# A change to a kernel

A Trainium2 kernel in Tile. Each change is traced through the code before it is run; then its result is given, and at the end why.

## The inputs

From the reference program:

~~~python
D_MODEL = 2048
BATCH = 1
SEQ = 256
DEPTH = 2
N_HEADS = 16
HEAD_DIM = 128
N_KV_HEADS = 4
Q_GROUP = N_HEADS // N_KV_HEADS
ATT_WIDTH = N_HEADS * HEAD_DIM
KV_WIDTH = N_KV_HEADS * HEAD_DIM
MOBA_BLOCK = 256
MOBA_TOPK = 3
Q_CHUNK = 128
SWA_WINDOW = 128
SWA_BLOCK = 128
NUM_BUCKETS = 32
MAX_DISTANCE = 128
D_FF = 5504
CONV_WIDTH = 3
N_A_LAYERS = DEPTH // 2
N_B_LAYERS = DEPTH - N_A_LAYERS
ALPHA = (2.0 * DEPTH) ** 0.25
BETA = (8.0 * DEPTH) ** -0.25
LN_EPS = 1e-5
NEG = -1e30
kernel_name = "yoco_moba_swa_convffn_deepnorm"
_drawn_inputs = setup_inputs
def setup_inputs(seed: int = 0) -> dict:
    key = jax.random.key(seed)
    ks = jax.random.split(key, 16)
    f32 = jnp.float32
    nrm = lambda k, shape, s: jax.random.normal(k, shape, f32) * s
    x = nrm(ks[0], (BATCH, SEQ, D_MODEL), 1.0)
    rel_bias = nrm(ks[1], (NUM_BUCKETS, N_HEADS), 0.5)
    qkv_scale = jnp.concatenate([jnp.ones((2 * ATT_WIDTH,), f32), jnp.full((ATT_WIDTH,), BETA, f32)])
    moba_w_qkv = nrm(ks[2], (N_A_LAYERS, D_MODEL, 3 * ATT_WIDTH), D_MODEL ** -0.5) * qkv_scale
    moba_w_o = nrm(ks[3], (N_A_LAYERS, ATT_WIDTH, D_MODEL), BETA * ATT_WIDTH ** -0.5)
    kv_scale = jnp.concatenate([jnp.ones((KV_WIDTH,), f32), jnp.full((KV_WIDTH,), BETA, f32)])
    swa_w_kv = nrm(ks[4], (D_MODEL, 2 * KV_WIDTH), D_MODEL ** -0.5) * kv_scale
    swa_w_q = nrm(ks[5], (N_B_LAYERS, D_MODEL, ATT_WIDTH), D_MODEL ** -0.5)
    swa_sinks = nrm(ks[6], (N_B_LAYERS, N_HEADS), 1.0)
    swa_w_o = nrm(ks[7], (N_B_LAYERS, ATT_WIDTH, D_MODEL), BETA * ATT_WIDTH ** -0.5)
    ffn_w_up = nrm(ks[8], (DEPTH, D_MODEL, 2 * D_FF), D_MODEL ** -0.5)
    ffn_conv_w = nrm(ks[9], (DEPTH, CONV_WIDTH, 2 * D_FF), CONV_WIDTH ** -0.5)
    ffn_conv_b = nrm(ks[10], (DEPTH, 2 * D_FF), 0.01)
    ffn_w_down = nrm(ks[11], (DEPTH, D_FF, D_MODEL), BETA * D_FF ** -0.5)
    ln_g = 1.0 + nrm(ks[12], (DEPTH, 2, D_MODEL), 0.02)
    ln_b = nrm(ks[13], (DEPTH, 2, D_MODEL), 0.02)
    return {"x": x, "rel_bias": rel_bias, "moba_w_qkv": moba_w_qkv, "moba_w_o": moba_w_o,
            "swa_w_kv": swa_w_kv, "swa_w_q": swa_w_q, "swa_sinks": swa_sinks, "swa_w_o": swa_w_o,
            "ffn_w_up": ffn_w_up, "ffn_conv_w": ffn_conv_w, "ffn_conv_b": ffn_conv_b,
            "ffn_w_down": ffn_w_down, "ln_g": ln_g, "ln_b": ln_b}
def setup_inputs(seed=0):
    import zlib
    import numpy as np
    out = dict(_drawn_inputs(seed))
    spreads = {}
    factors = {'swa_sinks': 25.728, 'ffn_conv_b': 8.0, 'rel_bias': 2.822, 'swa_w_q': 2.747}
    for name, (base, spread) in spreads.items():
        noise = np.random.default_rng([zlib.crc32(name.encode()), seed]).standard_normal(out[name].shape)
        drawn = base * np.exp(spread * noise) if base else spread * noise
        out[name] = __import__('jax').numpy.asarray(drawn.astype(out[name].dtype))
    for name, factor in factors.items():
        out[name] = (out[name] * factor).astype(out[name].dtype)
    return out
~~~

## The kernel

This version passes the check below. Parts that the changes do not touch are left out, as marked.

~~~python
import math
from contextlib import ExitStack
from itertools import cycle
import numpy as np
import concourse.bass as bass
import concourse.tile as tile
from concourse import mybir
from concourse.masks import make_identity
from concourse._compat import with_exitstack
F32 = mybir.dt.float32
F32R = mybir.dt.float32r
AF = mybir.ActivationFunctionType
ALU = mybir.AluOpType
AX = mybir.AxisListType
P = 128
T = 256
D = 2048
KB = D // P
NH = 16
KVH = 4
GRP = NH // KVH
DFF = 5504
FT = DFF // P
NCH = D // 512
NBUCKET = 32
MAXD = 128
SWA = 128
ALPHA = math.sqrt(2.0)
EPS = 1e-5
NEG = -1e30
SCALE = P ** -0.5
UL = 384
RAW_FIRST = 5
RAW_BUFS = 7
DMA_SCRATCH = 4096
HALF_BUFS = 4
AHEAD = HALF_BUFS - 1
HW = 1024
SHIFT = 8
PAD = 64
LINE = 8
SPARE = 4
WARM = 18
MEASURE = ((36, 38), (4, 3))
ENDING = 4
COLS = 2 * (((0, 4), (4, 8), (8, 12), (12, 16)),)
WINDOW_BLOCKS = 2 * (HALF_BUFS + SPARE)
WINDOW = WINDOW_BLOCKS // 2
OPENING = 4
TURNS = 12
TWO_ORDER = [(k, c) for k in range(12) for c in range(2)] + [(k, c) for c in range(2) for k in range(12, KB)]
QUADS = ((14, 12, 6, 6), (14, 12, 6, 0))
LEAD = ((4, 1), (4, 1))
TRAIL = (11, 4)
WO_LEAD = [(k, c) for c in range(2) for k in range(8, 12)] + [(k, 0) for k in range(12, 14)]
WO_MID = [(14, 0), (15, 0)]
WO_LAST = [(k, 1) for k in range(12, 16)]
S_EARLY = 8
S_DIRECT = 2
S_HELD = 2
SUM_AT = {3: 0, 1: 1, 2: 2, 4: 3}
TWO_QUADS = ((0, 1, 2, 4, 5, 6, 3), (5, 4, 0, 1, 2, 3))
SUMS_AHEAD = (0, 1)
SUMS_AT = {8: 0, 9: 1, 10: 2, 11: 3, 12: 4, 13: 5}
QUAD_LIST = [(l, n, j) for l in range(2) for n in range(4) for j in range(QUADS[l][n] // 2)]
DOWN_QUADS = [[q for q in QUAD_LIST if q[0] == l and q[1] < 2] for l in range(2)]
WO_QUADS = [[(l, 2, j) for j in range(QUADS[l][2] // 2)] for l in range(2)]
def quad_halves(l, n):
    if n >= 2:
        return wo_halves(QUADS[l][n])
    q = QUADS[l][n]
    plain = [(k, c) for c in range(2) for k in range(2 * q, FT)]
    two = lambda *b: ("w", *b, *(plain.pop(0) for _ in range(2 - len(b))))
    order = [two() for _ in range(LEAD[l][n])]
    tight = max(q - (len(plain) - (n * (WINDOW_BLOCKS + 2 * TRAIL[l]) or 6)) // 2, 0)
    for i, j in enumerate(j for j in TWO_QUADS[n] if 2 * j < q):
        for x in range(2):
            a, b = (4 * j + 2 * x, 0), (4 * j + 2 * x + 1, 0)
            sums = [("t", j, 2 * x), ("t", j, 2 * x + 1)]
            if i < tight - (0 if x else q // 2):
                order += [sums[0], two(a, b), sums[1]]
            else:
                order += [sums[0], two(a), sums[1], two(b)]
        order.append(two((4 * j + 1, 1), (4 * j + 3, 1)))
    return order + [two() for _ in range(len(plain) // 2)]
def wo_halves(q):
    halves = lambda bs: [("w", *bs[i:i + 2]) for i in range(0, len(bs), 2)]
    if q == 6:
        order = halves([(2 * p + 1, c) for c in range(2) for p in range(q)] + [(12, 0), (13, 0)])
        for i, j in enumerate((2, 0, 1)):
            t = [("t", j, x) for x in range(4)]
            order += t[:2] + halves([(4 * j, 0), (4 * j + 2, 0)]) + t[2:] + (halves(WO_MID) if i == 0 else [])
# ... lines 93 to 97 left out
    order = halves(WO_LEAD)
    sums, others = [("t", j, i) for j in range(len(q) // 2) for i in range(4)], halves(mid)
    while sums:
        order += [sums.pop(0)] + others[:1]
        others = others[1:]
    return order + others + halves(WO_LAST)
def raw_halves(l, n):
    return [h[1:] for h in quad_halves(l, n) if h[0] == "w"]
@with_exitstack
def trunk(ctx: ExitStack, tc: tile.TileContext, wst, wq, xT_in, x_in, relb, umask, sinks, conv_in, ln_g, ln_b, out):
    nc = tc.nc
    ctx.enter_context(tc.manual_schedule())
    const = ctx.enter_context(tc.tile_pool(name="const", bufs=1))
    stat = ctx.enter_context(tc.tile_pool(name="stat", bufs=4))
    big = ctx.enter_context(tc.tile_pool(name="big", bufs=1))
    wpool = ctx.enter_context(tc.tile_pool(name="wpool", bufs=RAW_BUFS))
    spool = ctx.enter_context(tc.tile_pool(name="spool", bufs=HALF_BUFS))
    psum = ctx.enter_context(tc.tile_pool(name="psum", bufs=4, space=bass.MemoryType.PSUM))
    dram = ctx.enter_context(tc.tile_pool(name="dram", bufs=1, space=bass.MemoryType.DRAM))
    gbp = ctx.enter_context(tc.tile_pool(name="gbp", bufs=1))
    tsum = {q: dram.tile([4, P, HW], F32, name=f"t{i}") for i, q in enumerate(QUAD_LIST)}
    source, used = [], iter(range(wst.shape[0]))
    def next_halves(width, shift=0):
        return [(wst[next(used)], shift) for _ in range(width * D // (P * HW))]
    def next_quads(l, n):
        return [(tsum[l, n, h[1]][h[2]] if h[0] == "t" else wst[next(used)], 0) for h in quad_halves(l, n)]
    for l, width in enumerate((D, KVH * P)):
        if QUADS[l][3]:
            source += next_halves(D // 2) + next_halves(D, SHIFT) + next_quads(l, 3) + next_halves(D, SHIFT)
        else:
            source += next_halves(width) + next_halves((2 * D, KVH * P + D)[l], SHIFT)
        source += next_quads(l, 2) + next_halves(D // 2) if QUADS[l][2] else next_halves(D)
        source += next_halves(2 * DFF, SHIFT) + next_quads(l, 0) + next_quads(l, 1)
    source, shifts = zip(*source)
# ... lines 132 to 135 left out
    def pieces(u):
        return (slice(0, HW // 2), slice(HW // 2, HW)) if u < RAW_FIRST else (slice(0, HW),)
    def load_weights(behind=None):
        u = todo["load"]
        if u < n_halves:
            raws[u] = wpool.tile([P, HW], F32, name="raw")
            for j, c in enumerate(pieces(u)):
                nc.sync.dma_start(raws[u][:, c], source[u][:, c])
                if behind:
                    behind(j)
            todo["load"] += 1
    def home(tile, j):
        return [tile[:, k:k + 2, :].rearrange("p a b -> p (a b)") for k in (4 * j, 4 * j + 2)]
    def high_upto(i, behind=None):
        while todo["high"] <= min(i, n_halves - 1):
# ... lines 151 to 153 left out
            else:
                wh = spool.tile([P, HW], F32R, name="wh")
                wl = spool.tile([P, HW + PAD], F32R, name="wl")[:, shifts[s]:shifts[s] + HW]
# ... lines 157 to 164 left out
    def low_piece(s, c):
        wh, wl = placed[s]
        nc.vector.tensor_tensor(out=wl[:, c], in0=raws[s][:, c], in1=wh[:, c].bitcast(F32), op=ALU.subtract)
    def split_upto(i, behind=None):
        while todo["low"] <= min(i, n_halves - 1):
            s = todo["low"]
            high_upto(s, behind)
            if len(pieces(s)) == 1:
                low_piece(s, slice(0, HW))
            placed.pop(s)
            raws.pop(s)
            load_weights()
            todo["low"] += 1
    slot = {"now": 0}
    before, behind, between_splits, ahead_of_splits = {}, {}, [], {}
    def at(n, f, *a, first=False):
        fs = before.setdefault(slot["now"] + n, [])
        fs.insert(0 if first else len(fs), (f, a))
    def soon(n, f, *a):
        ahead_of_splits.setdefault(slot["now"] + n, []).append((f, a))
    def pe_at(n, f, *a):
        behind.setdefault(slot["now"] + n, []).append((f, a))
    def run(agenda):
        for n in sorted(n for n in agenda if n <= slot["now"]):
            for f, a in agenda.pop(n):
                f(*a)
    def step():
        run(behind)
        slot["now"] += 1
# ... lines 194 to 207 left out
    big.tile([P, LINE], F32, name="gap")
    xT = big.tile([P, KB, 2 * T], F32R, name="xT")
    res = big.tile([P, 2, D], F32, name="res")
    st = big.tile([P, NH, 2 * T], F32R, name="st")
    def load_input():
        xc = res.rearrange("p t (a c) -> p (t a) c", c=T)
        def load_x(k, n=2, queue=nc.sync):
            queue.dma_start(xc[:, k:k + n], xT_in[:, k:k + n, :])
        def split_x(k, n=2):
            ks = slice(k, k + n)
            nc.scalar.activation(xT[:, ks, 0:T], xc[:, ks], AF.Copy)
            nc.vector.tensor_tensor(out=xT[:, ks, T:2 * T], in0=xc[:, ks], in1=xT[:, ks, 0:T].bitcast(F32),
                                    op=ALU.subtract)
# ... lines 221 to 237 left out
    def load_residual(t):
        nc.sync.dma_start(res[:, t, :], x_in[t * P:(t + 1) * P, :])
    for t in range(2):
        at(84 + 6 * t, load_residual, t)
    ident = const.tile([P, P], F32, name="ident")
    make_identity(nc, ident)
    warm = psum.tile([P, 512], F32, name="at")
    for _ in range(WARM):
        nc.tensor.transpose(warm[:, 0:P], ident, ident)
    few = const.tile([P, 56], F32, name="few")
# ... lines 248 to 253 left out
    sk = const.tile([P, NH], F32, name="sk")
    nsk = const.tile([P, NH], F32, name="nsk")
    def load_sinks():
        nc.sync.dma_start(sk, bass.AP(tensor=sinks.tensor, offset=sinks.offset, ap=[[0, P], [1, NH]]))
    at(98, load_sinks)
    def sum_weights(q, i):
        w, t = wq[QUAD_LIST.index(q)], tsum[q]
        def add(o, a):
            nc.gpsimd.dma_start(o, a, accum_op=ALU.add, max_dma_last_dim=8 * HW)
        if i < 4:
            nc.sync.dma_start(t[i], w[(0, 1, 1, 2)[i]])
        elif i < 6:
            add(t[i - 4], w[3])
        else:
            add(t[i - 4], t[(0, 2)[i - 6]])
    def plan_sums(quads, n0, period):
        for j, q in enumerate(quads):
            for i, m in ((0, 0), (1, 2), (4, 4), (2, 5), (5, 6), (3, 8), (6, 9), (7, 13)):
                at(n0 + int(j * period + m), sum_weights, q, i)
    def sums_at_end(q):
        for n, i in enumerate((0, 1, 4, 2, 5, 3, 6, 7)):
            at(1 + n, sum_weights, q, i)
    def load_bias(bias, l, h0, h1):
        (nc.gpsimd if l else nc.sync).dma_start(bias[:, h0:h1, :], relb[:, h0:h1, :])
    def mask_bias(bias, mask, h0, h1):
        b = bias[:, h0:h1, :]
        nc.vector.scalar_tensor_tensor(b, b, 1 / SCALE, mask.to_broadcast([P, h1 - h0, 2 * P]), op0=ALU.mult, op1=ALU.add)
    def cols(w, j):
        return w[:, j * P:(j + 1) * P]
    def ws_unit(acc):
        o = acc[:, 0:T]
        def high(wh, k, j, stop=False):
            nc.tensor.matmul(acc, cols(wh, j), xT[:, k, :], start=(k == 0), stop=stop)
        def low(wl, k, j):
            nc.tensor.matmul(o, cols(wl, j), xT[:, k, 0:T], start=False, stop=False)
# ... lines 289 to 303 left out
        def row(n, first):
            o, moving = (acc[:, 0:T], slice(0, T)) if n else (acc, slice(0, 2 * T))
            for k in range(KB):
                nc.tensor.matmul(o, cols(pair[k // 8][n], k % 8), xT[:, k, moving], start=(first and k == 0),
                                 stop=(not first and k == KB - 1), skip_group_check=True)
# ... lines 309 to 319 left out
        def high(u, t, ks):
            part = lambda a: a.rearrange("p (s t c) -> p s t c", s=2, t=2)[:, :, t, :]
            for k in ks:
                nc.tensor.matmul(part(accs[u]), cols(pair[u][k // 8][0], k % 8), part(xT[:, k, :]),
                                 start=(t == 0 and k == 0), stop=False)
# ... lines 325 to 340 left out
        def __init__(self, src, nk):
            self.src, self.nk, self.half, self.pos = src, nk, None, 0
        def block(self, ahead=AHEAD):
            if self.pos % 2 == 0:
                self.half = take(ahead)
            j = self.pos % 2
            self.pos += 1
            return [w[:, j * 512:(j + 1) * 512] for w in self.half]
        def mm(self, acc, k, t, wh, wl, first=0):
            sh = self.src(k)[:, t * P:(t + 1) * P]
            sl = self.src(k)[:, T + t * P:T + (t + 1) * P]
            nc.tensor.matmul(acc, sh, wh, start=(k == first), stop=False)
            nc.tensor.matmul(acc, sh, wl, start=False, stop=False)
            nc.tensor.matmul(acc, sl, wh, start=False, stop=(k == self.nk - 1))
# ... lines 355 to 390 left out
    def acc_tile():
        return psum.tile([P, 512], F32, name="acc")
    def minus(out, a, b):
        nc.vector.tensor_tensor(out=out, in0=a, in1=b, op=ALU.subtract)
    def by_block(a):
        return a.rearrange("p (a b) -> p a b", b=P)
    def four_sums(f, out):
        nc.vector.tensor_tensor(out=by_block(out[:, 0:T]), in0=by_block(f[:, 0, :]), in1=f[:, :, P:T], op=ALU.subtract)
        s = lambda i: out[:, i * P:(i + 1) * P]
        minus(s(2), s(1), f[:, 0, 0:P])
        nc.vector.tensor_tensor(out=s(3), in0=f[:, 1, 0:P], in1=s(2), op=ALU.add)
    def pair_sums(y, f, sm, a, b):
        def whole():
            z = y.bitcast(F32)
            nc.vector.tensor_tensor(out=f, in0=z[:, :, 0:T], in1=z[:, :, T:2 * T], op=ALU.add)
        def combine():
            four_sums(f, sm)
        return whole, combine, lambda: split_four(sm, a, b)
    def split_four(sm, a, b):
        nc.scalar.activation(a, by_block(sm), AF.Copy)
        minus(b, by_block(sm), a.bitcast(F32))
    def scale_shift():
        return [gbp.tile([P, D], F32, name=f"gb{i}") for i in range(2)]
    def two_chunks(l, which, n, src, quad_sums, fold, measure, at_end, scratch, at_half={}):
# ... lines 415 to 441 left out
        def bank(key):
            if key not in banks:
                banks[key] = acc_tile() if isinstance(key, tuple) else psum.tile([P, 512], F32, name="at")
            return banks[key]
        def chain(at_once):
            w = [scratch()[:, i * 512:(i + 1) * 512] for i in range(3)]
            at(0, nc.scalar.activation, w[0], banks["a"], AF.Copy)
            for m, (name, op, i, j, c, t) in enumerate((("s2", ALU.add, 1, 0, 0, 0), ("s3", ALU.add, 2, 1, 0, 1),
                                                        ("s1", ALU.subtract, 1, 1, 1, 0),
                                                        ("s1", ALU.subtract, 2, 2, 1, 1))):
                m, later = (m, 0) if at_once else (2 * m, 1)
                at(m, combine_banks, w[i], banks[name], w[j], op)
                at(m + later, fold, n + c, t, w[0 if name == "s2" else i])
        def evac(n, t, acc):
            fold(n, t, acc)
            if measure:
                measure(n, t)
        def combine_banks(o, a, b, op):
            nc.vector.tensor_tensor(out=o, in0=a, in1=b, op=op)
# ... lines 461 to 490 left out
    def project_out(src, nk, li, homes, preload, turnover=None, paired=None, early_sums=None, wo_sums=None, src_pair=None, direct=None, held=()):
# ... lines 492 to 494 left out
        if paired is not None:
            n_here = sum(len(quad_halves(l, n)) for n in range(2))
        elif QUADS[l][2]:
            n_here = len(quad_halves(l, 2)) + nk
        w0 = nexth["i"] + n_here - WINDOW
        n0 = w0 + WINDOW
        after = homes is not None
        aside.update({w0 + j: (xT, j) for j in range(SPARE)})
        def settle():
            ring, h = homes()
            aside.update({w0 - len(ring) + j: x for j, x in enumerate(ring) if x})
            aside.update({w0 + SPARE + j: h[j] for j in range(4)})
            aside.update({n0 + 4: h[4], n0 + 5: h[5], n0 + 6: h[0], n0 + 7: h[1]})
            first = w0 - len(ring) - AHEAD
            for i in range(first, w0 + 3):
                reach[i] = i + min(AHEAD + (i - first) * 3 // 5, len(ring) - 1)
            for i, s in enumerate((4, 6, 7, 9, 11, 12, 13), w0 - 4):
                reach[i] = min(max(reach[i], w0 + s), n0 + 5)
        stats = stat.tile([P, 2, NCH + 1, 6], F32, name="stats", bufs=1, padded_shape=[P, 2, NCH + 1, 8])
        opened = set()
        def load_gb():
            for i, a in enumerate((ln_g, ln_b)):
                nc.gpsimd.dma_start(gb[i], bass.AP(tensor=a.tensor, offset=a.offset + li * D, ap=[[0, P], [1, D]]))
        def load_gb_piece(n, i):
            a, c = (ln_g, ln_b)[i], slice(n * 512, (n + 1) * 512)
            nc.sync.dma_start(gb[i][:, c], bass.AP(tensor=a.tensor, offset=a.offset + li * D + n * 512,
                                                   ap=[[0, P], [1, 512]]))
        def add(out, a, b):
            nc.vector.tensor_tensor(out=out, in0=a, in1=b, op=ALU.add)
        ag, rs = {}, {}
        if not after:
            ms = stat.tile([P, 6], F32R, name="ms", bufs=1)
            parts = stat.tile([P, 6, 12], F32R, name="parts", bufs=1)
            as_rows = dram.tile([6, (NCH - 1) * 512], F32, name="rows")
            rank, third = [], []
        def fold(n, t, acc):
            z = res[:, t, n * 512:(n + 1) * 512]
            if (n, t) not in opened:
                opened.add((n, t))
                nc.vector.scalar_tensor_tensor(z, z, ALPHA, acc, op0=ALU.mult, op1=ALU.add)
            else:
                add(z, acc, z)
        def measure(n, t):
            nc.vector.bn_stats(stats[:, t, n, :], res[:, t, n * 512:(n + 1) * 512])
        def evac(n, t, acc):
            fold(n, t, acc)
            measure(n, t)
        def sums(p):
            return pair_sums(src_pair(p), paired[:, 0:2 * T].rearrange("p (a b) -> p a b", b=T),
                             paired[:, 2 * T:2 * T + 512], *quad_sums(p))
        def split_sums(p):
            a, b = (xT[:, 2 * p + i:2 * p + 4:2, :] for i in range(2))
            f = early_sums[p // 4][:, p % 4 * 512:(p % 4 + 2) * 512].rearrange("p (a b) -> p a b", b=512)
            nc.scalar.activation(a, f, AF.Copy)
            minus(b, f, a.bitcast(F32))
        def quad_sums(p):
            if wo_sums:
                return wo_sums(p)
            if p < S_EARLY:
                return by_block(xT[:, 2 * p, :]), by_block(xT[:, 2 * p + 1, :])
            if p < first_late:
                return direct(p)
            s, o = late_sums[(p - first_late) // 2], (p - first_late) % 2 * 1024
            return by_block(s[:, o:o + 512]), by_block(s[:, o + 512:o + 1024])
        def both_chunks(n, which, scratch, at_half={}):
            return two_chunks(l, which, n, src, quad_sums, fold, measure, after or not n, scratch, at_half)
        def moments(t):
            ag[t] = next(ring["ag"])
            nc.vector.bn_aggr(ag[t], stats[:, t, 0:NCH if after or not t else NCH + 1, :])
            sd = next(ring["sd"])
            nc.scalar.activation(sd, ag[t][:, 1:2], AF.Sqrt, bias=eps, scale=1.0)
            if t and after:
                nc.scalar.activation(junk, eps, preload)
            rs[t] = next(ring["rs"])
            return sd
        def norm(t, c):
            cs = slice(c[0] * P, c[1] * P)
            z = res[:, t, cs]
            nc.vector.scalar_tensor_tensor(z, z, ag[t][:, 0:1], gb[0][:, cs], op0=ALU.subtract, op1=ALU.mult)
            nc.vector.scalar_tensor_tensor(z, z, rs[t], gb[1][:, cs], op0=ALU.mult, op1=ALU.add)
            if not after:
                nc.sync.dma_start(out[t * P:(t + 1) * P, cs], z)
        def row_parts():
            sg = few[:, 0:24].rearrange("p (i c) -> p i c", i=2)
            for i, a in enumerate((ln_g, ln_b)):
                nc.gpsimd.dma_start(sg[:, i, :], bass.AP(tensor=a.tensor, offset=a.offset + li * D,
                                                         ap=[[12, P], [1, 12]]))
# ... lines 582 to 589 left out
        def rows():
            nc.gpsimd.dma_start(paired[0:6, 0:(NCH - 1) * 512], as_rows)
            for c, w in ((0, 1024), (1024, 512)):
                rank.append(wpool.tile([P, HW], F32R, name="raw")[0:6, 0:w])
                nc.scalar.activation(rank[-1], paired[0:6, c:c + w], AF.Copy)
        def scaled(n):
            z = res[:, 1, n * 512:(n + 1) * 512]
            nc.vector.tensor_tensor(out=z, in0=z, in1=gb[0][:, n * 512:(n + 1) * 512], op=ALU.mult)
        def last_piece(i):
            z = res[:, 1, (NCH - 1) * 512:]
            if i == 0:
                add(z, accs[1], z)
            else:
                add(z[:, 256:], accs[2][:, 0:256], z[:, 256:])
            nc.vector.bn_stats(stats[:, 1, NCH - 1 + i, :], z[:, i * 256:(i + 1) * 256])
        def centre(half):
            z = slice(D - 512 + half * 256, D - 256 + half * 256)
            nc.vector.scalar_tensor_tensor(res[:, 1, z], res[:, 1, z], ag[1][:, 0:1], gb[0][:, z],
                                           op0=ALU.subtract, op1=ALU.mult)
        def split_third():
            z = res[:, 1, 2 * 512:3 * 512]
            hl = wpool.tile([P, HW], F32R, name="raw")
            one = wpool.tile([P, HW], F32R, name="raw")[:, 0:P]
            third.extend((one, hl[:, 0:512], hl[:, 512:]))
            nc.scalar.activation(one, ident, AF.Copy)
            nc.scalar.activation(third[1], z, AF.Copy)
            minus(third[2], z, third[1].bitcast(F32))
        def finish(sd):
            part = lambda n, c=slice(0, 512): res[:, 1, n * 512:(n + 1) * 512][:, c]
            halves_of = (slice(0, 256), slice(256, 512))
            def store(n, c=slice(0, 512)):
                nc.sync.dma_start(out[P:2 * P, n * 512:(n + 1) * 512][:, c], part(n, c))
            def last_chunk(c):
                z = part(NCH - 1, c)
                nc.vector.scalar_tensor_tensor(z, z, rs[1], gb[1][:, D - 512:][:, c], op0=ALU.mult, op1=ALU.add)
                store(NCH - 1, c)
            mean = ag[1][:, 0:1]
            nc.gpsimd.tensor_copy(ms[:, 0:2], mean.to_broadcast([P, 2]))
            nc.gpsimd.tensor_tensor(out=ms[:, 2:3], in0=mean, in1=ms[:, 0:1].bitcast(F32), op=ALU.subtract)
            nc.scalar.activation(ms[:, 3:5], sd.to_broadcast([P, 2]), AF.Copy)
            sums = [psum.tile([P, 512], F32, name="at") for n in range(NCH - 1)]
            for n in range(2):
                nc.tensor.matmul(sums[n], ident, part(n), start=True, stop=False)
            for i in range(2):
                nc.tensor.matmul(sums[2], third[0], third[1 + i], start=(i == 0), stop=False)
            centre(0)
            nc.vector.reciprocal(rs[1], sd)
            minus(ms[:, 5:6], sd, ms[:, 3:4].bitcast(F32))
            pt = psum.tile([P, 512], F32, name="at")
            nc.tensor.transpose(pt[0:6, 0:P], ms.bitcast(F32), ident)
            msT = wpool.tile([P, HW], F32R, name="raw")[0:6, 0:P]
            nc.scalar.activation(msT, pt[0:6, 0:P], AF.Copy)
            for n in range(NCH - 1):
                nc.tensor.matmul(sums[n], msT, rank[n // 2][:, n % 2 * 512:n % 2 * 512 + 512], start=False, stop=True)
            last_chunk(halves_of[0])
            nc.scalar.activation(part(0), sums[0], AF.Copy, scale=rs[1])
            centre(1)
            last_chunk(halves_of[1])
            store(0)
            nc.scalar.activation(part(2), sums[2], AF.Copy, scale=rs[1])
            for c in halves_of:
                nc.vector.tensor_scalar(part(1, c), sums[1][:, c], rs[1], None, op0=ALU.mult)
                store(1, c)
            store(2)
        def turn(t, c):
            k0, k1 = c
            w = (k1 - k0) * P
            pt = psum.tile([P, 512], F32, name="at")
            for k in range(k0, k1):
                nc.tensor.transpose(pt[:, (k - k0) * P:(k - k0 + 1) * P], res[:, t, k * P:(k + 1) * P], ident)
            pt = pt[:, 0:w].rearrange("p (a b) -> p a b", b=P)
            nc.scalar.activation(xT[:, k0:k1, t * P:(t + 1) * P], pt, AF.Copy)
            return pt
        def low(t, c, pt):
            ks = slice(*c)
            nc.vector.tensor_tensor(out=xT[:, ks, T + t * P:T + (t + 1) * P], in0=pt,
                                    in1=xT[:, ks, t * P:(t + 1) * P].bitcast(F32), op=ALU.subtract)
        def late(t, i):
            last = i == WINDOW - 1
            if t == 0 and not after and i == WINDOW // 2:
                for s in range(2):
                    measure(NCH - 2, s)
                for n in range(NCH - 1):
                    scaled(n)
                split_third()
            if t == 0 and last:
                evac(NCH - 1, 0, accs[0])
                sd = moments(0)
# ... lines 678 to 680 left out
                if not after:
                    rows()
            if t == 1 and after:
                first = 3 if paired is None else 4
                if first <= i < first + 4:
                    c = COLS[0][i - first]
                    low(0, c, turn(0, c))
                if 5 <= i < 7:
                    high_upto(n0 + i + 1)
            if t == 1 and last:
                if after:
                    evac(NCH - 1, 1, accs[1])
                else:
                    last_piece(1)
                sd = moments(1)
                if after:
                    nc.vector.reciprocal(rs[1], sd)
                else:
                    finish(sd)
        if paired is not None:
            first_late = S_EARLY + S_DIRECT
            late_sums = [gbp.tile([P, D], F32R, name=f"gb{1 - i}") for i in range((QUADS[l][0] - first_late + 1) // 2)]
            gb = scale_shift()
            both = quad_halves(l, 0) + quad_halves(l, 1)
            last_of = lambda p0, p1=FT: max(i for i, h in enumerate(both) if h[0] == "w" and
                                            any(p0 <= k // 2 < min(p1, QUADS[l][i >= len(quad_halves(l, 0))])
                                                for k, _ in h[1:]))
            quads_end = last_of(0)
            for n in range(NCH):
                if after:
                    at(last_of(0) + 1 + 2 * n, load_gb_piece, n, 1)
                    at(last_of(first_late + 2) + 5 + 4 * n, load_gb_piece, n, 0)
                else:
                    for i in range(2):
                        at(quads_end - 4 + 2 * n + i, load_gb_piece, n, i)
            for i, p in ((1, 0), (2, 4), (3, 6), (6, 2)):
                at(i, split_sums, p)
            for i, sm in enumerate(held):
                at(4 + i, split_four, sm, *quad_sums(first_late + i))
            for p in range(first_late + len(held), QUADS[l][0]):
                for i, f in enumerate(sums(p)):
                    at(S_EARLY + 3 + 6 * (p - first_late - len(held)) + i, f)
            accs = both_chunks(0, 0, lambda: paired)
            for t in range(2):
                at(0, fold, 1, t, accs[t])
                at(MEASURE[l][1] + 3 * t, measure, 1, t)
            if after:
                settle()
            if not after:
                at(40, row_parts)
            accs = both_chunks(2, 1, lambda: paired)
            nc.scalar.activation(junk, eps, AF.Sqrt)
            if not after:
                accs.append(acc_tile())
            else:
                sums_at_end(WO_QUADS[1][0])
            mv.tilewise(accs, nk - WINDOW_BLOCKS, WINDOW_BLOCKS, late, None if after else lambda: last_piece(0))
            return lambda c: norm(1, c), (lambda c: turn(1, c), lambda c, pt: low(1, c, pt))
        gb = scale_shift()
        if QUADS[l][2]:
            quads_end = max(i for i, h in enumerate(quad_halves(l, 2)) if h[0] == "t" or h[1][0] < 2 * QUADS[l][2])
            for i in range(2 * NCH):
                at(quads_end + AHEAD + 1 + i, load_gb_piece, i // 2, i % 2)
            accs = both_chunks(0, 2, lambda: turnover.work.rearrange("p a b -> p (a b)"), {16: (turnover, settle)})
            for t in range(2):
                at(4, evac, 1, t, accs[t])
        else:
            load_gb()
        for n in range(2 if QUADS[l][2] else 0, NCH):
            accs = [acc_tile(), acc_tile()]
            if n == 1 and turnover:
                turnover()
            if n == 1 and after:
                settle()
            if n < NCH - 1:
# ... lines 756 to 758 left out
            else:
                nc.scalar.activation(junk, eps, AF.Sqrt)
                sums_at_end(DOWN_QUADS[l][SUMS_AHEAD[l]])
                mv.chunk(accs, late=late)
        return lambda c: norm(1, c), (lambda c: turn(1, c), lambda c, pt: low(1, c, pt))
    def closing(l, h):
        return h == NH - 1 or (l == 0 and h == NH // 2 - 1)
    def attention(pool, l, h, q, vt, k, bias, oT, pair):
        at_tile = lambda: psum.tile([P, 512], F32, name="at")
# ... lines 768 to 770 left out
        S = {}
        tiles = ((0, slice(0, P)), (1, slice(P, 3 * P)))
        def three(o, a, b, stop=True):
            for i, j in ((0, 0), (1, 0), (0, 1)):
                nc.tensor.matmul(o, a[i], b[j], start=(i == j), stop=(stop and j == 1))
        def scores():
            S["ps"] = ps = at_tile()
            nc.tensor.matmul(ps[:, 0:P], qT[:, 0:P], kT[:, 0:P], start=True, stop=True)
            three(ps[:, P:3 * P], (qs[:, 0, :], qs[:, 1, :]), (ks[:, 0, :], ks[:, 1, :]))
        def logits():
            S["L"] = L = pool.tile([P, 3 * P], F32, name="L", bufs=2)
            for t, c in tiles:
                nc.vector.tensor_tensor_reduce(L[:, c], S["ps"][:, c], bias[:, h, (1 - t) * P:2 * P], -SCALE,
                                               nsk[:, h:h + 1] if l else -NEG, ALU.add, ALU.min, nm[:, t:t + 1])
        def exponentials():
            L = S["L"]
            sm = next(ring["sm"])
            for t, c in tiles:
                nc.scalar.activation(L[:, c], L[:, c], AF.Exp, bias=nm[:, t:t + 1], scale=-1.0, accum_out=sm[:, t:t + 1])
            if l:
                es = next(ring["es"])
# ... lines 792 to 797 left out
        def normalise():
            L = S["L"]
            for t, c in tiles:
                nc.scalar.activation(L[:, c], L[:, c], AF.Copy, scale=rs[:, t:t + 1])
        def transposes():
            S["pt"], L = at_tile(), S["L"]
            pt = S["pt"]
            for j in range(3):
                nc.tensor.transpose(pt[:, j * P:(j + 1) * P], L[:, j * P:(j + 1) * P], ident)
        def probabilities():
            pt = S["pt"]
            if l:
                if h % 2 == 0:
                    pair["p"] = pool.tile([P, 2, 2, 3 * P], F32R, name="PS", bufs=1)
# ... lines 812 to 814 left out
            else:
                S["p"] = o = pool.tile([P, 2, T], F32R, name="PS", bufs=2)
                S["p1"] = p1 = pool.tile([P, P], F32, name="P1", bufs=2)
# ... lines 818 to 820 left out
        def values():
            S["po"] = po = at_tile()
            if l:
                part = lambda c: [pair["p"][:, i, :, c] for i in range(2)]
                three(po.rearrange("p (g c) -> p g c", g=2), vt[0:2], part(slice(0, T)), False)
                for i, j in ((0, 0), (1, 0), (0, 1)):
                    nc.tensor.matmul(po.rearrange("p (g c) -> p g c", g=2)[:, :, P:T], vt[2 + i], part(slice(T, 3 * P))[j],
                                     start=False, stop=(j == 1))
            else:
                three(po[:, 0:T], vt[0:2], [S["p"][:, i, :] for i in range(2)], False)
                nc.tensor.matmul(po[:, P:T], vt[2], S["p1"], start=False, stop=True)
        def outputs():
            po, n = S["po"][:, 0:(1 + l) * T].rearrange("p (g c) -> p g c", g=1 + l), slice(h - l, h + 1)
            nc.scalar.activation(oT[:, n, 0:T], po, AF.Copy)
            minus(oT[:, n, T:2 * T], po, oT[:, n, 0:T].bitcast(F32))
            if l and pair["sums"]:
                pair["sums"](po)
# ... lines 838 to 848 left out
    def layer_attention(l, rest, stage, turnover):
# ... lines 850 to 860 left out
            def early(t, i):
                if t == 0 and i == 5:
                    pts = [turn(c[j]) for j in range(2)]
                    low(c[0], pts[0])
                    norm(c[3])
                    low(c[1], pts[1])
                if t == 0 and i == 7:
                    low(c[2], turn(c[2]))
                if t == 1 and i == 1:
                    low(c[3], turn(c[3]))
                if t == 1 and i < HALF_BUFS:
                    split_upto(n0 + 8 + i)
# ... lines 873 to 875 left out
        bias = pool.tile([P, NH, 2 * P], F32, name="bias", bufs=1)
        mask = pool.tile([P, D], F32, name="xs", bufs=1)[:, None, 0:2 * P]
        at(2, (nc.sync, nc.gpsimd)[l].dma_start, mask[:, 0, :], umask[l])
        plan_sums([(l, 3, j) for j in (2, 0, 1) if 2 * j < QUADS[l][3]], 8, 13)
# ... lines 880 to 888 left out
        def v_group(accs=None):
            if not accs:
                accs = [acc_tile(), acc_tile()]
                Moving(lambda k: xT[:, k, :], KB).chunk(accs)
            return v_evac(accs)
# ... lines 894 to 908 left out
        def v_tiles():
            names = (("vh0", F32R), ("vl0", F32R)) + ((("vh1", F32R), ("vl1", F32R)) if l else (("v1", F32),))
            return [pool.tile([P, 512], dt, name=name, bufs=1 if l else 2) for name, dt in names]
        def v_evac(accs):
            vt = v_tiles()
            def evac():
                for t in range(2):
                    nc.scalar.activation(vt[2 * t], accs[t], AF.Copy)
                    if l or t == 0:
                        minus(vt[2 * t + 1], accs[t], vt[2 * t].bitcast(F32))
            at(0, evac)
            return vt
        def v_quads():
            opened, vts = set(), [v_tiles() for c in range(2)]
            def put(c, t, a):
                vh, vl, v1 = vts[c - 2]
                o = v1 if t else res[:, 1, (c - 2) * 512:(c - 1) * 512]
                if (c, t) not in opened:
                    opened.add((c, t))
                    nc.scalar.activation(o, a, AF.Copy)
                    return
                nc.vector.tensor_tensor(out=o, in0=a, in1=o, op=ALU.add)
                if t == 0:
                    at(c - 1, split_v, vh, vl, o)
            def split_v(vh, vl, o):
                nc.scalar.activation(vh, o, AF.Copy)
                minus(vl, o, vh.bitcast(F32))
# ... lines 936 to 941 left out
        def sum_scratch():
            w = pool.tile([P, 1024], F32, name="fs", bufs=1)
            return w[:, 0:512].rearrange("p (a b) -> p a b", b=T), w[:, 512:]
        def sum_values(p):
            if not places:
                places.extend(gbp.tile([P, D], F32R, name=f"gb{i}") for i in range(2))
            if p == 4:
                places.append(pool.tile([P, D], F32R, name="xs", bufs=1))
            f, sm = sum_scratch()
            return pair_sums(xT[:, 2 * p:2 * p + 2, :], f, sm, *value_sums(p))
        def value_sums(p):
            a = places[p // 2][:, p % 2 * 1024:(p % 2 + 1) * 1024]
            return by_block(a[:, 0:512]), by_block(a[:, 512:])
        def wo_sums(p):
            a = homes[p // 2][:, p % 2 * 1024:(p % 2 + 1) * 1024]
            return by_block(a[:, 0:512]), by_block(a[:, 512:])
        def sum_heads(h):
            if h == 8:
                homes.extend(gbp.tile([P, D], F32R, name=f"gb{i}") for i in range(2))
            if h == 12:
                homes.append(pool.tile([P, D], F32R, name="xs", bufs=1))
            p = SUMS_AT.get(h)
            if p is not None:
                f, sm = sum_scratch()
                for i, step in enumerate(pair_sums(oT[:, 2 * p:2 * p + 2, :], f, sm, *wo_sums(p))):
                    at(6 + i, step)
        def sum_outputs(p):
            if p >= QUADS[l][2]:
                return None
            if p % 2 == 0:
                homes.append(pool.tile([P, D], F32R, name="xs", bufs=1) if p == 4 else
                             gbp.tile([P, D], F32R, name=f"gb{p // 2}"))
            def both_heads(po):
                f, sm = sum_scratch()
                _, combine, split = pair_sums(None, f, sm, *wo_sums(p))
                nc.scalar.activation(f, po, AF.Copy)
                at(1, combine)
                at(2, split)
            return both_heads
        def feat_unit(name, bufs, split, last=False):
            acc = acc_tile()
            ws_unit(acc)
            o = pool.tile([P, T], F32, name=name, bufs=bufs)
            parts = pool.tile([P, 2, split.stop - split.start], F32R, name=name + "s", bufs=bufs)
            def evac():
                nc.scalar.activation(o, acc[:, T:2 * T], AF.Copy)
                nc.vector.tensor_tensor(out=o, in0=acc[:, 0:T], in1=o, op=ALU.add)
                if split.start:
                    nc.vector.tensor_copy(parts[:, 0, :], o[:, split])
                    low()
            def low():
                minus(parts[:, 1, :], o[:, split], parts[:, 0, :].bitcast(F32))
            def high():
                nc.scalar.activation(parts[:, 0, :], o[:, split], AF.Copy)
                low()
# ... lines 997 to 1017 left out
        else:
            vt = v_group(kept)
            ks = [feat_unit("kT", KVH, slice(0, T)) for _ in range(KVH)]
            for h in range(NH):
                q = feat_unit("qT", 2, slice(P, T), h == NH - 1)
                j = h // GRP
                pair = {"sums": sum_outputs(h // 2)} if h % 2 == 0 else pair
                attention(pool, l, h, q, [v[:, j * P:(j + 1) * P] for v in vt], ks[j], bias, oT, pair)
        return project_out(lambda k: oT[:, k, :], NH, 2 * l, turnover.homes, AF.Gelu_apprx_tanh, turnover,
                           wo_sums=wo_sums if QUADS[l][2] else None)
    class FeedForward:
        def __init__(self, l, stage):
            self.l, self.stage = l, stage
        def __call__(self):
            self.pool = pool = self.stage(f"ffn{self.l}")
            self.up = pool.tile([P, FT - NH, 2 * T], F32R, name="up", bufs=1)
            self.cw = pool.tile([P, FT, 2, 4], F32, name="cw", bufs=1)
            self.work = pool.tile([P, 6, T], F32, name="work", bufs=1)
            self.turn = [0, 1, 0]
            nc.gpsimd.dma_start(self.cw, conv_in[self.l])
        def homes(self):
            x, h = ([(tile, j) for j in range(n)] for tile, n in ((xT, SPARE), (self.up, 6)))
            return x + h[:4] + HALF_BUFS * [None] + h[4:], h
        def place(self, n):
            self.turn[n] ^= 1
            return self.work[:, 2 * n + self.turn[n], :]
        def block(self, k):
            return st[:, k, :] if k < NH else self.up[:, k - NH, :]
        def pair(self, p):
            return st[:, 2 * p:2 * p + 2, :] if 2 * p < NH else self.up[:, 2 * p - NH:2 * p - NH + 2, :]
        def direct(self, p):
            d = 4 * (p - S_EARLY)
            b = st[:, 2 * d:2 * d + 8:2, :] if d < NH // 2 else self.up[:, 2 * d - NH:2 * d - NH + 8:2, :]
            return b[:, :, P:2 * P], b[:, :, T + P:2 * T]
        def run(self, rest):
# ... lines 1053 to 1058 left out
            def between(i):
                if i == OPENING - 1:
                    low(cc[0], turn(cc[0]))
                    norm(cc[3])
                if OPENING <= i < OPENING + 3:
                    c = cc[i - OPENING + 1]
                    low(c, turn(c))
                    if i > OPENING:
                        split_upto(n0 + i + 1)
            def conv(i, s, acc, c):
                w = self.cw[:, i, s, :]
                h = self.place(0)
                nc.scalar.activation(h, acc[:, T:2 * T], AF.Copy)
                nc.vector.tensor_tensor(out=h, in0=acc[:, 0:T], in1=h, op=ALU.add)
                nc.vector.tensor_scalar(c, h, w[:, 2:3], w[:, 3:4], op0=ALU.mult, op1=ALU.add)
                nc.vector.scalar_tensor_tensor(c[:, 1:T], h[:, 0:T - 1], w[:, 1:2], c[:, 1:T], op0=ALU.mult, op1=ALU.add)
                nc.vector.scalar_tensor_tensor(c[:, 2:T], h[:, 0:T - 2], w[:, 0:1], c[:, 2:T], op0=ALU.mult, op1=ALU.add)
            def gate(i, g, v):
                nc.vector.tensor_tensor(out=g, in0=g, in1=v, op=ALU.mult)
            def store(i, g):
                b = self.block(i)
                nc.scalar.activation(b[:, 0:T], g, AF.Copy)
                nc.vector.tensor_tensor(out=b[:, T:2 * T], in0=g, in1=b[:, 0:T].bitcast(F32), op=ALU.subtract)
            cs, early, held = {}, [], []
            def sums(p):
                if not early:
                    early.extend(scale_shift())
                four_sums(self.work[:, 2:4, :], early[p // 4][:, p % 4 * 512:(p % 4 + 1) * 512])
            def more_sums(p):
                sm = psum.tile([P, 512], F32, name="at")
                four_sums(self.work[:, 2:4, :], sm)
                if p < S_EARLY + S_DIRECT:
                    at(1, split_four, sm, *self.direct(p))
                else:
                    held.append(sm)
            def after(u, acc):
                i, s = divmod(u, 2)
                cs[s] = self.place(1 + s)
                at(0, conv, i, s, acc, cs[s])
                if s == 0:
                    at(1, nc.scalar.activation, cs[0], cs[0], AF.Gelu_apprx_tanh)
                else:
                    at(0, gate, i, cs[0], cs[1])
                    at(1, store, i, cs[0])
                    if i % 2 and i < 2 * S_EARLY:
                        at(1, sums, i // 2)
                    elif i % 2 and i < 2 * (S_EARLY + S_DIRECT + S_HELD):
                        at(1, more_sums, i // 2)
            mine = DOWN_QUADS[l][SUMS_AHEAD[l] + 1:]
            plan_sums(mine, 0, (4 * FT - 18) / (len(mine) + 1.5))
            accs = [acc_tile() for _ in range(OPENING)]
            def opened(u):
                after(u, accs[u])
                if u < 2:
                    split_upto(n0 + 2 * OPENING + 2 * u + 1)
            ws_opening(accs, between, opened)
            for u in range(OPENING, 2 * FT):
                acc = acc_tile()
                if u < TURNS:
                    ws_unit(acc)
                else:
                    ws_turns(acc, u % 2 == 1)
                after(u, acc)
            homes = None
            if l == 0:
                x, h = ([(tile, j) for j in range(n)] for tile, n in ((xT, SPARE), (st, 4)))
                homes = lambda: (x + HALF_BUFS * [None], h + [(self.up, j) for j in range(2)])
            return project_out(self.block, FT, 2 * l + 1, homes, AF.Exp,
                               paired=self.work.rearrange("p a b -> p (a b)"), early_sums=early, src_pair=self.pair,
                               direct=self.direct, held=held)
    with ExitStack() as held:
        def stage(name):
            held.close()
            return held.enter_context(tc.tile_pool(name=name, bufs=2))
        rest = None
# ... lines 1134 to 1136 left out
def _bucket(d):
    n = np.maximum(d, 0)
    me = NBUCKET // 2
    nf = np.maximum(n, 1).astype(np.float32)
    large = me + (np.log(nf / np.float32(me)) / np.float32(math.log(MAXD / me)) * np.float32(NBUCKET - me)).astype(np.int32)
    return np.where(n < me, n, np.minimum(large, NBUCKET - 1))
def _distance():
    return P + np.arange(P)[:, None] - np.arange(2 * P)
def _masks():
    d = _distance()
    return np.stack([np.where(m, 0.0, NEG) for m in (d >= 0, (d >= 0) & (d < SWA))]).astype(np.float32)
def _by_distance(rel_bias):
    return rel_bias[_bucket(_distance())].transpose(0, 2, 1)
def _still(w):
    k, n = w.shape
    return w.reshape(2, k // P // 2, P, n // P, P).transpose(3, 0, 2, 1, 4).reshape(n // P, 2, P, HW)
def _moving(w):
    k, n = w.shape
    b = w.reshape(k // P, P, n // 512, 512).transpose(2, 0, 1, 3).reshape(-1, 2, P, 512)
    return b.transpose(0, 2, 1, 3).reshape(-1, P, HW)
def _moving_two(w):
    b = w.reshape(KB, P, 2, 512)
    return np.stack([b[k, :, c] for k, c in TWO_ORDER]).reshape(-1, 2, P, 512).transpose(0, 2, 1, 3).reshape(-1, P, HW)
def _paired(w, l, n):
    b = w.reshape(-1, P, 2, 512)
    seq = np.stack([b[k, :, c] for h in raw_halves(l, n) for k, c in h])
    return seq.reshape(-1, 2, P, 512).transpose(0, 2, 1, 3).reshape(-1, P, HW)
def _quads(w_down, w_o, w_v):
    def block(l, n, k, c):
        w, c = ((w_down[l], c), (w_down[l], 2 + c), (w_o[l], c), (w_v, 2 + c))[n]
        return w[k * P:(k + 1) * P, c * 512:(c + 1) * 512]
    def half(l, n, j, i, c):
        return np.concatenate([block(l, n, 4 * j + 2 * x + i, c) for x in range(2)], 1)
    return np.stack([np.stack([half(*q, i, c) for i, c in ((0, 0), (1, 1), (1, 0), (0, 1))]) for q in QUAD_LIST])
# ... lines 1171 to 1180 left out
    def ffn(l):
        up = w_up[l]
        parts.append(np.stack([_still(up[:, :DFF]), _still(up[:, DFF:])], 1).reshape(-1, P, HW))
        for n in range(2):
            parts.append(_paired(w_down[l][:, n * 1024:(n + 1) * 1024], l, n))
    def wo(l, w):
        if QUADS[l][2]:
            parts.append(_paired(w[:, 0:1024], l, 2))
            parts.append(_moving(w[:, 1024:]))
        else:
            parts.append(_moving(w))
# ... lines 1192 to 1199 left out
def kernel(**inputs):
# ... lines 1201 to 1221 left out
    for name, v in host.items():
        v = np.ascontiguousarray(v)
        arrays[f"in_{name}_dram"] = v
        ap[name] = nc.dram_tensor(f"in_{name}_dram", v.shape, mybir.dt.from_np(v.dtype), kind="ExternalInput").ap()
    o = nc.dram_tensor("out_0_dram", (T, D), F32, kind="ExternalOutput").ap()
# ... lines 1227 to 1232 left out
~~~

## The check

Each version is built for the chip and then run in the instruction-level simulator with its race detector on. The run must end, and the outputs must be finite and agree with the reference within bounds. A version can fail by a data race, a semaphore race, a deadlock, NaN or inf, wrong values, a read of memory that it has not written, or a refusal by the build. The simulator fills memory that was never written with NaN and refuses most reads of bytes that still belong to an earlier tile. Tile gives a tile its slot at its first write; tiles of one tag take their slots in the order in which the code first writes them, while other ready work may be reordered; a deadlock over slots is found when the kernel is built. The race detector takes semaphore waits and drains, with what follows from them, as order. Queue order serves between TensorE's matmuls and transposes, except in the row-tile case below; on another engine it does not order a compute instruction's write after an earlier compute instruction's read, whatever the distance. It also counts as data races, when nothing orders them, two engines on one PSUM bank and 32-partition quadrant, reads included; two matmuls from different row tiles of one tiling mode into one bank and quadrant; and two Pool instructions in which different Q7 cores both read or both write the same 16 partitions, the cores being counted from each operand's start partition. A wait on an engine's compute instruction covers its earlier compute instructions. Most reads of SBUF or PSUM bytes last written under another tensor's name are refused, padding included.

## Change 1, to the kernel above

~~~diff
--- before.py
+++ after.py
@@ -49,17 +49,17 @@
 OPENING = 4
 TURNS = 12
 TWO_ORDER = [(k, c) for k in range(12) for c in range(2)] + [(k, c) for c in range(2) for k in range(12, KB)]
-QUADS = ((14, 12, 6, 6), (14, 12, 6, 0))
+QUADS = ((16, 12, 6, 6), (16, 12, 6, 0))
 LEAD = ((4, 1), (4, 1))
 TRAIL = (11, 4)
 WO_LEAD = [(k, c) for c in range(2) for k in range(8, 12)] + [(k, 0) for k in range(12, 14)]
 WO_MID = [(14, 0), (15, 0)]
 WO_LAST = [(k, 1) for k in range(12, 16)]
 S_EARLY = 8
-S_DIRECT = 2
+S_DIRECT = 3
 S_HELD = 2
 SUM_AT = {3: 0, 1: 1, 2: 2, 4: 3}
-TWO_QUADS = ((0, 1, 2, 4, 5, 6, 3), (5, 4, 0, 1, 2, 3))
+TWO_QUADS = ((0, 1, 6, 2, 4, 5, 7, 3), (5, 4, 0, 1, 2, 3))
 SUMS_AHEAD = (0, 1)
 SUMS_AT = {8: 0, 9: 1, 10: 2, 11: 3, 12: 4, 13: 5}
 QUAD_LIST = [(l, n, j) for l in range(2) for n in range(4) for j in range(QUADS[l][n] // 2)]
@@ -554,7 +554,8 @@
                 return by_block(xT[:, 2 * p, :]), by_block(xT[:, 2 * p + 1, :])
             if p < first_late:
                 return direct(p)
-            s, o = late_sums[(p - first_late) // 2], (p - first_late) % 2 * 1024
+            i = p - first_late if p < first_late + 4 else p - first_late - 2
+            s, o = late_sums[i // 2], i % 2 * 1024
             return by_block(s[:, o:o + 512]), by_block(s[:, o + 512:o + 1024])
         def both_chunks(n, which, scratch, at_half={}):
             return two_chunks(l, which, n, src, quad_sums, fold, measure, after or not n, scratch, at_half)
@@ -699,12 +700,13 @@
                     finish(sd)
         if paired is not None:
             first_late = S_EARLY + S_DIRECT
-            late_sums = [gbp.tile([P, D], F32R, name=f"gb{1 - i}") for i in range((QUADS[l][0] - first_late + 1) // 2)]
+            late_sums = [gbp.tile([P, D], F32R, name=f"gb{1 - i}") for i in range(2)]
             gb = scale_shift()
             both = quad_halves(l, 0) + quad_halves(l, 1)
-            last_of = lambda p0, p1=FT: max(i for i, h in enumerate(both) if h[0] == "w" and
-                                            any(p0 <= k // 2 < min(p1, QUADS[l][i >= len(quad_halves(l, 0))])
-                                                for k, _ in h[1:]))
+            last_of = lambda p0, p1=FT, m=1: max(i for i, h in enumerate(both) if i < len(quad_halves(l, 0)) or m
+                                                 if (h[0] == "t" and p0 // 2 == h[1] and p1 < FT) or h[0] == "w" and
+                                                 any(p0 <= k // 2 < min(p1, QUADS[l][i >= len(quad_halves(l, 0))])
+                                                     for k, _ in h[1:]))
             quads_end = last_of(0)
             for n in range(NCH):
                 if after:
@@ -717,9 +719,12 @@
                 at(i, split_sums, p)
             for i, sm in enumerate(held):
                 at(4 + i, split_four, sm, *quad_sums(first_late + i))
-            for p in range(first_late + len(held), QUADS[l][0]):
+            for p in range(first_late + len(held), first_late + 4):
                 for i, f in enumerate(sums(p)):
                     at(S_EARLY + 3 + 6 * (p - first_late - len(held)) + i, f)
+            for p in range(first_late + 4, QUADS[l][0]):
+                for i, f in enumerate(sums(p)):
+                    at(last_of(p - 2, p - 1, 0) + 2 + i, f)
             accs = both_chunks(0, 0, lambda: paired)
             for t in range(2):
                 at(0, fold, 1, t, accs[t])
@@ -1087,10 +1092,12 @@
             def more_sums(p):
                 sm = psum.tile([P, 512], F32, name="at")
                 four_sums(self.work[:, 2:4, :], sm)
-                if p < S_EARLY + S_DIRECT:
+                if p < S_EARLY + S_DIRECT - 1:
                     at(1, split_four, sm, *self.direct(p))
-                else:
-                    held.append(sm)
+                    return
+                held.append(sm)
+                if p == S_EARLY + S_DIRECT:
+                    at(1, split_four, held.pop(0), *self.direct(p - 1))
             def after(u, acc):
                 i, s = divmod(u, 2)
                 cs[s] = self.place(1 + s)
@@ -1105,7 +1112,7 @@
                     elif i % 2 and i < 2 * (S_EARLY + S_DIRECT + S_HELD):
                         at(1, more_sums, i // 2)
             mine = DOWN_QUADS[l][SUMS_AHEAD[l] + 1:]
-            plan_sums(mine, 0, (4 * FT - 18) / (len(mine) + 1.5))
+            plan_sums(mine, 0, (4 * FT - 6) / (len(mine) + 1.5))
             accs = [acc_tile() for _ in range(OPENING)]
             def opened(u):
                 after(u, accs[u])
~~~

### Trace

1. The hunks, in order.
- `QUADS` raises n=0 from 14 to 16 in both layers, so quad j=7 (blocks k=28..31) is added. This changes `QUAD_LIST`, `tsum`, `wq` and the `wst` order.
- `S_DIRECT` goes from 2 to 3, so `first_late` is 11 and `direct(10)` is in use. `TWO_QUADS[0]` becomes (0,1,6,2,4,5,7,3).
- `quad_sums` gives p=15 index 2, which is p=13's place.
- `late_sums` is fixed at two tiles. `last_of` gains a "t" clause and `m`.
- The late loop splits into p=13,14 and p=15.
- `more_sums` delays direct pair 10, through PSUM tag "at".
- The `plan_sums` period numerator goes from 154 to 166.

2. The new `quad_halves(l, 0)`, run by hand. `plain` has 2*(43-32)=22 blocks and the lead of 4 halves takes 8, leaving 14. `tight` is 16-(14-6)//2=12 and q//2=8. At x=0 the tight form holds for i<4, and at x=1 always. Quads i=0..3 take 7 halves each, and i=4..7 take 8 each with 2 plain blocks each. That uses 8 blocks; 6 are left, or 3 halves. The total is 4+28+32+3=67. The "w" halves number 35, or 70 blocks, and 22+8*6=70 agrees, so no pop meets an empty list. The positions are j=0 4..10, j=1 11..17, j=6 18..24, j=2 25..31, j=4 32..39, j=5 40..47, j=7 48..55, j=3 56..63, plain 64..66. `_paired` uses the same `raw_halves`, so the host's order follows. The `_quads` stack follows `QUAD_LIST`.

3. Which source blocks may `direct(10)` overwrite? d=8, and `d < NH // 2` is false, so b is `up[:, 0:8:2]`: k=16,18,20,22, columns P:2P and T+P:2T (token half 1). Raw quad weights are (even,0), (odd,0) and (odd,1). As a 2x2 scheme over (t, parity) that leaves (t=1, even) needed by the sums alone. Chunk pair n=0 covers k<32 and n=1 covers k<24 by quads. k=22 is below 24, so no plain product reads the overwritten part. The product lines in `two_chunks` are left out, but the already used direct(8) and direct(9) rest on the same layout.

4. Is it written too early? Blocks 16 to 22 are written by `store`, the last at i=22. `more_sums(10)` appends its bank and returns. `more_sums(11)` is queued after `store` of i=23 in the same slot, appends, and then queues `split_four` with `held.pop(0)`, which is sum 10, and `self.direct(10)`. Store 22 lies before it in program order, so it does not clobber the sums. Nor does a later sum read the lost part: sum 11 comes from `self.work[:, 2:4, :]`, and `sums(p)` later runs only for p=13,14,15, blocks 26..31. That closes the delay as correct.

5. The list `held`. p=8 and p=9 split and return. p=10 gives [10], p=11 gives [10,11] then [11], and p=12 gives [11,12]. `project_out` enumerates it with `quad_sums(first_late + i)`, p=11 and 12. These match, and `len(held)` is 2, so the loop starts at 13.

6. PSUM slots of tag "at" (4). The run holds at most sums 10, 11 and perhaps 12, and sum 10 is released a slot after 11. At most three are live. In `project_out` two are held until slots 4 and 5. The quad banks begin at slot 4 (t), with w at 5 and the next t at 6. In the old order these three positions had the same kinds, so a third "at" bank is not asked for sooner. The denser form shows only from position 7, after both held sums are read. The exact bank opening is in the left-out part of `two_chunks`.

7. The places of the late sums. p=11 and 12 are in `late_sums[0]` (tag gb1), at 0 and 1024. p=13 and 14 are in `late_sums[1]` (gb0). p=15 has i=15-11-2=2, so `late_sums[1]` at 0. The gb1 early sums are last read at slot 3 and the first late write is at 4. The gb0 early sums are last read at slot 6 (`split_sums` 2), and p=13 is split at 13. No slot cycle appears.

8. Is p=13 finished before p=15 takes its bytes? `last_of(13, 14, 0)` looks only at i<67. The "t" clause has 13//2=6, giving t halves up to 23. The "w" clause needs k of 26 or 27, giving half 24, ((25,1),(27,1)). The result is 24, so the steps run at 26, 27, 28. p=13 belongs only to quad 6, positions 18..24. In n=1 quads cover p<12, so 13 is never asked again. The write at 28 follows the last read, and Tile orders it as WAR.

9. Is every sum ready for its quad? Quad 6 starts at 18: p=12 is split at 5 and p=13 at 13. Quad 7 starts at 48: p=14 is split at 19 and p=15 at 28. Quad 1 starts at 11: `split_sums` 2 ran at 6. Quad 5 at 40 uses direct(10) and p=11. All are ready.

10. The scratch `paired`. Sums 13, 14 and 15 use it at 11..13, 17..19 and 26..28, with no overlap. `chain` uses it too. Its call sites are left out, but it combines banks that quad 3 still feeds at 56..63, so it should come later.

11. The gb loads. `last_of(first_late + 2)` is p0=13 with p1=FT, so the "t" clause is false; "w" gives half 55, and n=1 caps at 12. gb0 loads start at 60, after quad 7's last read of `late_sums[1]`. gb1 loads wait for `last_of(0)`, deep in n=1, after quad 5, which is first there. In layer 1 they start at `quads_end - 4` (gb0) and `quads_end - 3` (gb1), also after quad 5 and quad 7. The placement of tags holds.

12. Do the weight sums arrive before the loads? Layer 0 has `mine` of 13 quads: 166/14.5=11.4, so the last step is at int(12*11.4+13)=150. Layer 1 has 12: 12.3 each, last 148. The up projection has 172 halves, and the first t is at half 176. Lookahead of 7 raw and a few split halves puts its load around 165 or later. So sums precede loads in program order, and Tile waits for the accumulating DMAs. Within one quad the order of m is kept by `int`. Who plans quad 0 of layer 1 is in left-out lines.

13. The ring near the end. `n_here` is recomputed from the lists and `w0` counts from the end. n=1's order has not changed, with quad 5 first, so (up,0), (up,1) and direct(10) are free long before halves n0+4 and n0+5. SBUF tiles do not grow.

14. Legality: `split_four` to `up[:, 0:8:2]` has shape [P,4,128], as for st. `four_sums` in PSUM has one PSUM input per instruction. The new operands raise no objection.

15. Weighing up: the riskiest access is p=15's overwrite of p=13, closed by `at(last_of(p - 2, p - 1, 0) + 2 + i, f)` giving 26..28 against a last read at 24. Next is `direct(10)`, closed by the delay to `more_sums(11)`. Leftover risk lies in the hidden `two_chunks` and a slightly larger rounding error. The forecast is that the version passes.

Verdict before the run: it passes the check (chance of passing: 80 in 100).

### Result

The version passed the check. It also gave the right result on a Trainium2 chip.

## Why change 1 passed

A near version deadlocked:

~~~text
DeadlockException: Deadlock detected!
Tile raw_8540 (needed by I-8914, InstActivation from kernel.py::410) is waiting for a slot of tag 'raw' (without tag= or offset=, a tile's tag is its name) of pool 'wpool' (bufs=7); all of that tag's slots are held by raw_8834, raw_8848, raw_8860, raw_8872, raw_8884, raw_8897, raw_8912.
If the tiles on a line above must be live at the same time, raise bufs= for their tag or give some of them another tag.
  line 1232, in kernel: with tile.TileContext(nc) as tc:
~~~

From that version to this one:

~~~diff
--- before.py
+++ after.py
@@ -60,5 +60,5 @@
 S_HELD = 2
 SUM_AT = {3: 0, 1: 1, 2: 2, 4: 3}
-TWO_QUADS = ((0, 1, 2, 4, 5, 6, 7, 3), (5, 4, 0, 1, 2, 3))
+TWO_QUADS = ((0, 1, 6, 2, 4, 5, 7, 3), (5, 4, 0, 1, 2, 3))
 SUMS_AHEAD = (0, 1)
 SUMS_AT = {8: 0, 9: 1, 10: 2, 11: 3, 12: 4, 13: 5}
@@ -555,8 +555,6 @@
             if p < first_late:
                 return direct(p)
-            i, o = (p - first_late) // 2, (p - first_late) % 2 * 1024
-            if i == len(late_sums):
-                late_sums.append(wpool.tile([P, HW], F32R, name="raw"))
-            s = late_sums[i]
+            i = p - first_late if p < first_late + 4 else p - first_late - 2
+            s, o = late_sums[i // 2], i % 2 * 1024
             return by_block(s[:, o:o + 512]), by_block(s[:, o + 512:o + 1024])
         def both_chunks(n, which, scratch, at_half={}):
@@ -706,7 +704,8 @@
             gb = scale_shift()
             both = quad_halves(l, 0) + quad_halves(l, 1)
-            last_of = lambda p0, p1=FT: max(i for i, h in enumerate(both) if h[0] == "w" and
-                                            any(p0 <= k // 2 < min(p1, QUADS[l][i >= len(quad_halves(l, 0))])
-                                                for k, _ in h[1:]))
+            last_of = lambda p0, p1=FT, m=1: max(i for i, h in enumerate(both) if i < len(quad_halves(l, 0)) or m
+                                                 if (h[0] == "t" and p0 // 2 == h[1] and p1 < FT) or h[0] == "w" and
+                                                 any(p0 <= k // 2 < min(p1, QUADS[l][i >= len(quad_halves(l, 0))])
+                                                     for k, _ in h[1:]))
             quads_end = last_of(0)
             for n in range(NCH):
@@ -721,7 +720,10 @@
             for i, sm in enumerate(held):
                 at(4 + i, split_four, sm, *quad_sums(first_late + i))
-            for p in range(first_late + len(held), QUADS[l][0]):
+            for p in range(first_late + len(held), first_late + 4):
                 for i, f in enumerate(sums(p)):
                     at(S_EARLY + 3 + 6 * (p - first_late - len(held)) + i, f)
+            for p in range(first_late + 4, QUADS[l][0]):
+                for i, f in enumerate(sums(p)):
+                    at(last_of(p - 2, p - 1, 0) + 2 + i, f)
             accs = both_chunks(0, 0, lambda: paired)
             for t in range(2):
~~~

The easiest place to break was the home of sum p=15, the one sum more than two `gb` tiles hold. The passing version gives it p=13's bytes through `i = p - first_late if p < first_late + 4 else p - first_late - 2`. That is safe because `TWO_QUADS[0]` puts quad 6 third (positions 18..24), and `at(last_of(p - 2, p - 1, 0) + 2 + i, f)` runs the steps at 26, 27 and 28. Quad 7 starts only at 48. In the near version's order quad 6 sits at 40..47, so the same formula would give 49..51, after quad 7 has begun (not run).

The near version instead used `late_sums.append(wpool.tile([P, HW], F32R, name="raw"))`. Its message says raw_8540 waits for a slot while seven later-numbered raw tiles hold all `bufs=7`. The tile is created when the sums are planned but first written by an activation, I-8914, at line 410, which by the printed line counts is the one in `split_four`. By then `split_upto` has refilled each freed slot at once through `load_weights()`. The holders are likely released only by splits issued behind I-8914. The rule comes from the message and the stated slot rule: a slot is taken at first write, and none was spare. The passing version takes no raw tile there.

The trace in hindsight. The forecast was right. Steps 7, 8 and 9 decided it: p=15 in p=13's place, last read 24, steps 26..28, quad 7 from 48; all recount correctly. Step 7's "No slot cycle appears" holds because each late tile is first written after the last read of the early sums on its `gb` tag, and no prefetch refills those tags in between. Step 6 overcounts with "At most three are live": sum 10 is split one slot after sum 11, before sum 12 is made, so two are. Step 14's "`four_sums` in PSUM has one PSUM input per instruction" is false for the first, which has none; the other two have one, still legal. Steps 3 (product lines), 6 (bank opening), 10 (`chain` calls) and 12 (lookahead, layer 1's quad 0) rested on left-out lines. The pass, on the chip too, settles those doubts and the rounding worry of step 15.

To carry over. When a change needs one more long-lived buffer, check whether its tag's slots are all kept full by a prefetch at the moment of its first write. If it reuses another buffer's bytes instead, count the last read of the old data and the first read of the new in the actual consumption order.
